# A change to a kernel

A Trainium2 kernel in Tile. Each change is traced through the code before it is run; then its result is given, and at the end why.

## The inputs

From the reference program:

~~~python
D_MODEL = 1024
BATCH = 1
SEQ = 512
DEPTH = 2
N_EVEN = (DEPTH + 1) // 2
N_ODD = DEPTH // 2
EPS = 1e-6
NEG_INF = -1e30
Q_BLOCK = 128
FOX_WIDTH = D_MODEL // 2
FOX_HEAD_DIM = 64
FOX_HEADS = FOX_WIDTH // FOX_HEAD_DIM
SC_WIDTH = D_MODEL - FOX_WIDTH
SC_GROUPS = SC_WIDTH // 64
SC_K = 3
AB_IN = 3 * FOX_WIDTH + FOX_HEADS + 3 * SC_WIDTH
LRU_WIDTH = D_MODEL
LRU_BW = 256
LRU_BLOCKS = LRU_WIDTH // LRU_BW
RG_CONV_K = 4
RG_C = 8.0
RG_MIN_RAD = 0.9
RG_MAX_RAD = 0.999
MEM_LEN = 256
MEM_HEADS = 4
MEM_HEAD_DIM = D_MODEL // MEM_HEADS
D_FF = ((8 * D_MODEL // 3 + 255) // 256) * 256
D_MIX = D_MODEL
POOL_WIDTH = D_MIX // 4
POOL_WINDOWS = (2, 4, 8, 16)
POOL_GROUP_DIM = POOL_WIDTH // len(POOL_WINDOWS)
NSA_WIDTH = D_MIX - POOL_WIDTH
N_Q_HEADS = 8
HEAD_DIM = NSA_WIDTH // N_Q_HEADS
N_KV_GROUPS = 2
HEADS_PER_GROUP = N_Q_HEADS // N_KV_GROUPS
KV_WIDTH = N_KV_GROUPS * HEAD_DIM
N_BRANCHES = 3
CMP_STRIDE = 16
CMP_BLOCK = 2 * CMP_STRIDE
SLC_BLOCK = 64
WINDOW = 512
def setup_inputs(seed=0):
    out = dict(first_inputs(seed))
    for name, value in second_inputs(seed + 1).items():
        if name != "x":
            out[name + "_2"] = value
    return out
def setup_inputs(seed=0):
    import zlib
    import numpy as np
    out = dict(_drawn_inputs(seed))
    spreads = {}
    factors = {'g_mix_post': 2.668,
     'g_cross_pre': 3.039,
     'g_cross_post': 2.722,
     'g_ffn_pre': 2.776,
     'g_ffn_post': 3.911,
     'c_conv_b': 3.164,
     'c_b_a': 39.359,
     'c_b_i': 8.0,
     'pool_scale_2': 22.623,
     'cmp_pos_k_2': 90.331,
     'cmp_k_w1_2': 2.841,
     'cmp_k_w2_2': 2.874,
     'cmp_pos_v_2': 33.072,
     'ln1_b_2': 3.445,
     'b_gate_2': 2.855}
    for name, (base, spread) in spreads.items():
        noise = np.random.default_rng([zlib.crc32(name.encode()), seed]).standard_normal(out[name].shape)
        drawn = base * np.exp(spread * noise) if base else spread * noise
        out[name] = jnp.asarray(drawn.astype(out[name].dtype))
    for name, factor in factors.items():
        out[name] = (out[name] * factor).astype(out[name].dtype)
    return out
~~~

## The kernel

This version passes the check below. Parts that the changes do not touch are left out, as marked.

~~~python
from contextlib import ExitStack
import numpy as np
import concourse.bass as bass
import concourse.tile as tile
from concourse import mybir
from concourse._compat import with_exitstack
F32 = mybir.dt.float32
F32R = mybir.dt.float32r
AF = mybir.ActivationFunctionType
OP = mybir.AluOpType
AX = mybir.AxisListType
P = 128
T = 512
NT = T // P
D = 1024
ND = D // P
# ... lines 17 to 22 left out
DFF = 2816
# ... lines 24 to 38 left out
ROWS = [((k * P, P, 0),) for k in range(ND)]
# ... lines 40 to 60 left out
        ent.append(((n,), ND, lambda i, n=n: _cols(i[n][0])))
# ... lines 62 to 69 left out
            ent.append(((n, l), HD2, lambda i, n=n, l=l: _rows(i[n][l])))
    q = np.arange(P)
    ent.append((("ident",), P, lambda i: np.eye(P, dtype=np.float32)))
    ent.append((("causal",), P, lambda i: np.where(q[:, None] >= q[None, :], 0.0, NEG).astype(np.float32)))
    ent.append((("hm8",), 8, lambda i: (q[:, None] % 32 == np.arange(8)[None, :]).astype(np.float32)))
    ent.append((("hm4",), 4, lambda i: np.where(q[:, None] // 32 == np.arange(4)[None, :], 0.5, 0.0).astype(np.float32)))
    win = np.where(q < 64, [[2], [8]], [[4], [16]]).astype(np.float32)
    ent.append((("invw",), 2, lambda i: (1.0 / win).T.astype(np.float32)))
    ent.append((("rc16",), 32, lambda i: (1.0 / np.minimum(np.arange(1, 17)[None, None, :], win.T[:, :, None])).reshape(P, 32).astype(np.float32)))
    t = np.arange(4)[None, :, None] * P + q[:, None, None]
    n = np.arange(32)[None, None, :]
    ok = ((16 * n + 31 <= t) & (n < 31)).reshape(P, P)
    ent.append((("cadd",), P, lambda i: np.where(ok, 0.0, NEG).astype(np.float32)))
    ent.append((("cmul",), P, lambda i: ok.astype(np.float32)))
    at, o = {}, 0
    for key, n, _ in ent:
        at[key] = (o, n)
        o += n
    return ent, at, o
def _kt(name, idx, rows, c0, cn):
    return tuple((name, idx, r, rn, c0, cn, 0, P * j) for j, (r, rn) in enumerate(rows))
def _full(k0, n, base=0, step=P):
    return [(base + (k0 + j) * step, step) for j in range(n)]
def _pieces(base, tile):
    return tuple((base + HD2 * s + f, n, r) for s, f, n, t, r in PACK if t == tile)
def _width(key):
    w = max(b[7] + b[5] for b in key)
    return w + (-w) % P if w < UNIT else w
def _pack(order, inp):
    out = np.zeros((len(order), P, UNIT), np.float32)
    for u, key in enumerate(order):
        for name, idx, r, rn, c, cn, to_r, to_c in key:
            out[u, to_r:to_r + rn, to_c:to_c + cn] = inp[name][idx][r:r + rn, c:c + cn]
    return out
class _Weights:
    def __init__(self, nc, pool, src, order, record):
        self.nc, self.pool, self.src, self.order, self.record = nc, pool, src, order, record
# ... lines 107 to 112 stand in the diff
        splits = min(splits, n, min(self.held, default=self.used) + WBUFS)
        loads = min(loads, n)
        while self.split < splits or (self.loaded < loads and self.loaded - self.split <= LOADS):
            if self.loaded < loads and self.loaded - self.split <= LOADS:
                i = self.loaded
                w = _width(self.order[i])
                s = pool.tile([P, UNIT], F32, tag="ws", bufs=LOADS + 1, name=f"ws{i}")
                nc.sync.dma_start(s[:, :w], self.src[i, :, :w])
                self.stage[i] = s
                self.loaded += 1
                continue
            i = self.split
            w = _width(self.order[i])
            s = self.stage.pop(i)
            h = pool.tile([P, UNIT], F32R, tag="wh", bufs=WBUFS, name=f"wh{i}")
            l = pool.tile([P, UNIT], F32R, tag="wl", bufs=WBUFS, name=f"wl{i}")
            nc.scalar.activation(h[:, :w], s[:, :w], AF.Copy)
            self.high.append((i, l[:, :w], s[:, :w], h[:, :w]))
            self.parts[i] = (h, l)
            self.split += 1
# ... lines 133 to 139 stand in the diff
            self._ahead(self.split + n + LOADS, self.split + n)
    def start(self):
        if not self.record:
            self._ahead(LOADS + 1, 0)
    def take(self, key, hold=False, ahead=AHEAD):
        i = self.used
        if hold:
            self.held.add(i)
        if self.record:
            self.order.append(key)
            self._ahead(i + 1, i + 1)
        else:
            assert self.order[i] == key, (i, key, self.order[i])
            self._low(i + ahead - 1)
            self._ahead(i + 1 + ahead + LOADS, i + 1 + ahead)
        self._low(i)
        self.used += 1
        self.behind()
        h, l = self.parts.pop(i)
        return (h, l, i) if hold else (h, l)
    def release(self, units):
        self.held -= {u[2] for u in units}
def _run_all(gen):
    try:
        while True:
            next(gen)
    except StopIteration as e:
        return e.value
def _weave(main, fill, rate):
    due = 0.0
    for _ in main:
        due += rate
        while due >= 1.0:
            due -= 1.0
            next(fill, None)
    for _ in fill:
        pass
class _Stages:
    def __init__(self):
        self.live = []
    def tick(self):
        self.live = [g for g in self.live if next(g, self) is not self]
    def add(self, gen):
        if next(gen, self) is not self:
            self.live.append(gen)
    def flush(self):
        while self.live:
            self.tick()
class _Group:
    def __init__(self, core, keysets, rhs, rows, parts):
        self.c, self.rhs, self.rows, self.parts, self.n = core, rhs, rows, parts, len(keysets)
        self.keys = list(zip(*keysets))
        self.at = [(i, j) for i, keys in enumerate(self.keys) for j in range(_width(keys[0]) // P)]
        self.units, self.pss = {}, None
    def step(self, part, k):
        c = self.c
        self.pss = self.pss or [c.ps() for _ in range(self.n)]
        i, j = self.at[k]
        several = len(self.parts) > 1
        if part == 0 and j == 0:
            self.units[i] = [c.W.take(key, True, 0 if several else AHEAD) for key in self.keys[i]]
        (t0, t1), r = self.parts[part], self.rows[k]
        b = [x[:, t0:t1] for x in self.rhs(k)]
        w = slice(P * j, P * j + P)
        for ps, u in zip(self.pss, self.units[i]):
            c.mm3(ps[:, t0:t1], (u[0][:r, w], u[1][:r, w]), b, k == 0, k == len(self.rows) - 1)
        if part == len(self.parts) - 1 and self.at[k + 1:k + 2] != [(i, j + 1)]:
            c.W.release(self.units.pop(i))
class _Products:
    def __init__(self, core, keys, rhs, rows, grouped):
        self.c, self.keys, self.rhs, self.rows, self.grouped = core, keys, rhs, rows, grouped
        self.done = 0
    def step(self):
        if self.done == 0:
            self.group = _Group(self.c, [self.keys(m) for m in range(self.grouped)], self.rhs, self.rows, ((0, T),))
        self.group.step(0, self.done)
        self.done += 1
    def early(self, chunks, there):
        c, behind = self.c, [None, None]
        for k in chunks + [None, None]:
            while k is not None and not there(k):
                yield "out"
# ... lines 222 to 228 stand in the diff
                yield "unit"
                self.step()
            behind = [k, last]
    def full(self):
        if self.grouped:
            while self.done < len(self.rows):
                self.step()
            yield from enumerate(self.group.pss)
        for m in range(self.grouped, ND - TAIL):
            yield m, _run_all(self.c.lin(self.keys(m), self.rhs, self.rows))
    def tail(self):
        c, tiles, K = self.c, {}, len(self.rows)
        for half, (t0, t1) in enumerate(HALVES):
            for m in range(ND - TAIL, ND):
                if half == 0:
                    tiles[m] = c.ps(), [c.W.take(key, True) for key in self.keys(m)]
                ps, units = tiles[m]
                at = [(u, slice(P * j, P * j + P)) for u, key in zip(units, self.keys(m)) for j in range(_width(key) // P)]
                for k in range(K):
                    (wh, wl, _), w = at[k]
                    r = self.rows[k]
                    c.mm3(ps[:, t0:t1], (wh[:r, w], wl[:r, w]), [x[:, t0:t1] for x in self.rhs(k)], k == 0, k == K - 1)
                if half == 1:
                    c.W.release(units)
                yield half, m, ps
class _Squares:
    def __init__(self, core):
        self.c, self.parts = core, None
    def add(self, m, src, t0, t1):
        c, act = self.c, self.c.nc.scalar.activation
        if self.parts is None:
            self.parts = [c.t("acc", 2), c.t("sq", 2)]
        if m in (0, ND - 1):
            act(self.parts[m > 0][:, t0:t1], src, AF.Square)
            return
        acc, sq = self.parts[0][:, t0:t1], c.t()[:, t0:t1]
        act(sq, src, AF.Square)
        c.nc.gpsimd.tensor_tensor(acc, acc, sq, op=OP.add)
class _Rms:
# ... lines 268 to 280 left out
        self.ps = self.c.ps()
# ... lines 282 to 287 left out
    def steps(self):
        c, nc, g = self.c, self.c.nc, self.g
        rest = None
        for half, (t0, t1) in enumerate(HALVES):
            for k in range(ND):
                x, t, hh = c.x[:, k, t0:t1], c.t()[:, t0:t1], c.hh[:, k, t0:t1]
# ... lines 294 to 296 left out
                c.hi(hh, x, 1.0 if g is None else g[:, k:k + 1])
# ... lines 298 to 303 left out
    def _low(self, k, t0, t1):
        c, nc, g = self.c, self.c.nc, self.g
        x, hh, hl = c.x[:, k, t0:t1], c.hh[:, k, t0:t1], c.hl[:, k, t0:t1]
        if g is None:
            c.lo(hl, x, hh)
            nc.gpsimd.tensor_scalar(x, x, ALPHA, 1.0, op0=OP.mult, op1=OP.mult)
        else:
            nc.vector.scalar_tensor_tensor(hl, x, g[:, k:k + 1], hh.bitcast(F32), op0=OP.mult, op1=OP.subtract)
            self.x2.add(k, x, t0, t1)
class _LayerNorm:
# ... lines 314 to 316 left out
    def tile(self, m, ps, t0, t1):
        c, nc = self.c, self.c.nc
        x, src = c.x[:, m, t0:t1], ps[:, t0:t1]
        if self.scale is None:
# ... lines 321 to 325 left out
        if m == 1:
# ... lines 327 to 329 left out
            for k in range(ND):
                on = nc.vector if k < 2 else nc.gpsimd
                on.tensor_tensor(c.x[:, k], c.x[:, k], shift, op=OP.subtract)
# ... lines 333 to 341 left out
        ps = self.ps = c.ps()
        c.compact(ps[:, :2], self.d, 2, 2 * half)
        c.compact(ps[:, 2:4], self.x2.parts, 2, 2 * half)
    def factors(self, half):
        c, nc, ps = self.c, self.c.nc, self.ps
# ... lines 347 to 350 left out
        nc.vector.tensor_tensor(v, e, v, op=OP.subtract)
# ... lines 352 to 356 left out
    def steps(self):
        c, nc = self.c, self.c.nc
        rest = None
        for half, (t0, t1) in enumerate(HALVES):
            R, C = self.RC[half][:, :HALF], self.RC[half][:, HALF:]
            for k in range(ND):
# ... lines 363 to 366 left out
                nc.vector.tensor_tensor(t, t, C, op=OP.subtract)
                nc.gpsimd.tensor_scalar(f, t, g, b, op0=OP.mult, op1=OP.add)
                if self.out is not None:
                    nc.sync.dma_start(self.out[k * P:(k + 1) * P, t0:t1], f)
                else:
                    nc.scalar.activation(c.hh[:, k, t0:t1], t, AF.Identity, scale=g, bias=b)
# ... lines 373 to 379 left out
    def _low(self, k, f, t0, t1):
        c = self.c
        c.lo(c.hl[:, k, t0:t1], f, c.hh[:, k, t0:t1])
        c.nc.gpsimd.tensor_scalar(c.x[:, k, t0:t1], f, ALPHA, 1.0, op0=OP.mult, op1=OP.mult)
class _Core:
    def __init__(self, ctx, tc, w, pv, ramp, xT, memT, out, order, record):
# ... lines 386 to 388 left out
        _, at, npv = _params()
        const = ctx.enter_context(tc.tile_pool(name="const", bufs=1))
        main = ctx.enter_context(tc.tile_pool(name="main", bufs=1))
        wpool = ctx.enter_context(tc.tile_pool(name="weights", bufs=1))
        self.tmp = ctx.enter_context(tc.tile_pool(name="tmp", bufs=1))
        self.psum = ctx.enter_context(tc.tile_pool(name="psum", bufs=1, space=bass.MemoryType.PSUM))
        ctx.enter_context(tc.manual_schedule())
        self.x = main.tile([P, ND, T], F32, name="x")
        self.hh = main.tile([P, ND, T], F32R, name="hh")
        self.hl = main.tile([P, ND, T], F32R, name="hl")
# ... lines 399 to 403 left out
        self.W = _Weights(nc, wpool, w, order, record)
        self.bg = _Stages()
        self.W.behind = self.bg.tick
# ... lines 407 to 410 left out
        self.W.start()
# ... lines 412 to 429 left out
    def ps(self, tag="ps"):
        return self.psum.tile([P, T], F32, tag=tag, bufs=6 if tag == "ps" else 2, name=tag)
    def lo(self, out, src, hi):
        self.nc.vector.tensor_tensor(out, src, hi.bitcast(F32), op=OP.subtract)
    def hi(self, out, src, scale=1.0):
        self.nc.scalar.activation(out, src, AF.Copy, scale=scale)
    def split(self, h, l, src):
        self.hi(h, src)
        self.lo(l, src, h)
    def cut(self, k):
        self.W.boost()
        self.split(self.hh[:, k], self.hl[:, k], self.y[:, k])
# ... lines 442 to 444 left out
        mm(ps, ah, bh, start=start, stop=False)
        mm(ps, ah, bl, start=False, stop=False)
        mm(ps, al, bh, start=False, stop=stop)
    def h(self, k, rows=P, c0=0, c1=T):
        return self.hh[:rows, k, c0:c1], self.hl[:rows, k, c0:c1]
    def lin(self, keys, rhs, rows, M=P, N=T, tag="ps"):
        ps = None
        k, K = 0, len(rows)
        for key in keys:
            yield "unit"
            ps = ps or self.ps(tag)
            wh, wl = self.W.take(key)
# ... lines 457 to 474 left out
        ps = self.ps("Y")[:, :d.shape[-1]]
        self.nc.tensor.matmul(ps, self.ones, d, start=True, stop=True)
# ... lines 477 to 479 left out
    def compact(self, ps, accs, n, j0=0):
# ... lines 481 to 490 left out
        ps = self.ps("Y")
        self.compact(ps, accs, n)
        return self.rpow(ps, n)
    def factor(self, sums, products):
        next(products)
        next(products)
        r = self.rstd(sums)
        d = self.diag(r, NT)
        ps = _run_all(products)
        return ps, r, self.spread(d)
    def keep(self, ps, w=T, tag="R", bufs=2):
# ... lines 502 to 504 left out
    def prenorm(self, g):
        sums = _Squares(self)
        for c in range(ND):
            x = self.x[:, c]
            self.hi(self.hh[:, c], x, g[:, c:c + 1])
            self.nc.vector.scalar_tensor_tensor(self.hl[:, c], x, g[:, c:c + 1], self.hh[:, c].bitcast(F32),
                                                op0=OP.mult, op1=OP.subtract)
            sums.add(c, x, 0, T)
        return sums.parts
    def join(self, products, post, first, hooks={}):
        for m, ps in products.full():
# ... lines 516 to 518 left out
        tail = products.tail()
# ... lines 520 to 525 left out
        def advance(n):
            nonlocal done
            while done < n:
                next(steps)
                self.W.boost()
                done += 1
        for j, (_, m, ps) in enumerate(tail):
            advance(J["pre"][j])
            post.tile(m, ps, HALF, T)
            self.W.boost(J['boost'])
# ... lines 536 to 541 left out
        if first is None:
# ... lines 543 to 557 left out
    def out(self, name, idx, rows, order, rhs=None, grouped=GROUPED):
        keys = lambda m: [tuple((name, idx, r, n, m * P, P, to, P * j) for j, k in enumerate(order[k0:k0 + 4])
                                for r, n, to in rows[k]) for k0 in (0, 4)]
        return _Products(self, keys, rhs or (lambda k: self.h(order[k])), [P] * ND, grouped)
    def ffn_keys(self, l, gate, up, j):
        return [self.lin_keys(name, l, c0 + j * P) for name, c0 in (gate, up)]
    def ffn(self, l, gate, up, down, first, sums, done, post, nxt):
        nc = self.nc
        def hidden(pg, pu, hh, hl, R):
            th, a, b = self.t(), self.t(), self.t()
            g = pg
            if R is not None:
# ... lines 570 to 575 left out
            yield
            if R is not None:
                nc.vector.tensor_tensor(b, b, R, op=OP.mult)
            self.hi(hh, b)
            yield
            self.lo(hl, b, hh)
        R = None
        with self.tc.tile_pool(name="ffn", bufs=1) as pool:
            for p, (j0, n) in enumerate(PARTS):
                hh = pool.tile([P, 8, T], F32R, tag="hidh", name=f"hidh{p}")
                hl = pool.tile([P, 8, T], F32R, tag="hidl", name=f"hidl{p}")
                rows = [P] * ND
                tiles = [keys for j in range(n) for keys in self.ffn_keys(l, gate, up, j0 + j)]
                if sums is not None and p == 0:
                    ps, _, R = self.factor(sums, self.lin(tiles[4], self.h, rows))
                    first, R = first + [ps], self.keep(R)
                for j in range(n):
                    pg, pu = (first.pop(0) if first else _run_all(self.lin(tiles[2 * j + i], self.h, rows)) for i in range(2))
                    self.bg.add(hidden(pg, pu, hh[:, j], hl[:, j], R))
                self.bg.flush()
                keys = lambda m: [_kt(down, l, _full(j0 + k0, min(4, n - k0)), m * P, P) for k0 in range(0, n, 4)]
                rhs = lambda k: (hh[:, k], hl[:, k])
                if p < len(PARTS) - 1:
                    for m in range(ND):
                        done(m, p, _run_all(self.lin(keys(m), rhs, [P] * n)))
            return self.join(_Products(self, keys, rhs, [P] * n, 0), post, nxt)
    def ffn1(self, l, first, state, post, nxt):
        nc = self.nc
        def done(m, p, ps):
            y = self.y[:, m]
            if p == 0:
                nc.scalar.activation(y, ps, AF.Copy, scale=0.5)
            else:
                nc.vector.scalar_tensor_tensor(y, ps, 0.5, y, op0=OP.mult, op1=OP.add)
        return self.ffn(l, ("w_ffn_gu", 0), ("w_ffn_gu", DFF), "w_ffn_down", first, state, done, post, nxt)
    def ffn2(self, l, n, first, post, nxt):
        def done(m, p, ps):
# ... lines 613 to 619 stand in the diff
    def __init__(self, gen):
        self.gen, self.due = gen, 0.0
        self.kind = next(gen, None)
    def step(self):
        self.kind = next(self.gen, None)
    def units(self):
        while self.due >= 1.0 and self.kind == "unit":
            self.due -= 1.0
            self.step()
    def finish(self):
        while self.kind:
            self.step()
def _pipe(jobs, ready=lambda n: None, fills=()):
    live, n = [], 0
    jobs = list(jobs)
    while n < len(jobs) or live:
        work = []
        for fill, due in fills:
            fill.due += due(n)
            if fill.kind == "out":
                work.append((OUT, fill.step))
            work.append((FILL, fill.units))
        if n < len(jobs):
            ready(n)
            live.append(jobs[n])
        for job in list(live):
            now = next(job, None)
            if now is None:
                live.remove(job)
            else:
                work += now
        for _, f in sorted(work, key=lambda w: w[0]):
            f()
        n += 1
class _Attention:
    def __init__(self, core, pool, stride, chunks, probs=5):
        self.c, self.pool, self.stride, self.chunks, self.probs = core, pool, stride, chunks, probs
    def tile(self, scores, i, n, turned, gate=None, last=None, aside=lambda: None):
        c, nc = self.c, self.c.nc
        m, z, r = c.s(1), c.s(1), c.s(1)
        box = {}
        def start():
            box["s"] = scores()
        def largest():
            nc.vector.tensor_reduce(m, box["s"][:, :n], axis=AX.X, op=OP.max, negate=True)
            aside()
        def exp():
            p = box["p"] = self.pool.tile([P, n], F32, tag=f"p{n}" if self.chunks == 2 else "p",
                                              bufs=self.probs, name="p")
            nc.scalar.activation(p, box["s"][:, :n], AF.Exp, bias=m, accum_out=z)
# ... lines 670 to 678 stand in the diff
                nc.tensor.transpose(ps[:, k * P:(k + 1) * P], box["p"][:, k * P:(k + 1) * P], c.ident)
        def high():
            if not turned:
                w = self.stride * (self.chunks - 1) + T
                turned[:] = [self.pool.tile([P, w], F32R, tag=f"pt{x}", name=f"pt{x}") for x in "hl"]
            box["src"] = box["t"][:, :n].rearrange("p (k q) -> p k q", q=P)
            box["view"] = []
            for pt in turned:
                base = pt[:, i * P:i * P + P]
                box["view"].append(bass.AP(tensor=base.tensor, offset=base.offset,
                                           ap=[base.ap[0], [self.stride, n // P], [1, P]]))
            nc.scalar.activation(box["view"][0], box["src"], AF.Copy)
        yield [(SCORES, start)]
        yield [(MAX, largest), (EXP, exp)]
        yield [(FACTOR, factor)]
        for _ in range(self.probs - 4):
            yield []
        yield [(TURN, turn)]
        yield [(HIGH, high), (LOW, lambda: c.lo(box["view"][1], box["src"], box["view"][0]))]
        if last is not None:
            values, take = last
            yield [(VALUES, values)]
            yield [(AFTER, take)]
    def keys(self, turned, k, q0):
        o = self.stride * k
        return [pt[:, o + q0:o + T] for pt in turned]
def log1p_exp(c, out, e, s2):
    nc = c.nc
    nc.vector.tensor_scalar(out, e, 2.0, None, op0=OP.add)
    nc.vector.reciprocal(out, out)
    nc.vector.tensor_tensor(out, out, e, op=OP.mult)
    nc.vector.tensor_tensor(s2, out, out, op=OP.mult)
    nc.vector.tensor_scalar(e, s2, 2.0 / 17, None, op0=OP.mult)
    yield
    for n in (15, 13, 11, 9, 7, 5, 3):
        nc.vector.scalar_tensor_tensor(e, e, 2.0 / n, s2, op0=OP.add, op1=OP.mult)
    yield
    nc.vector.scalar_tensor_tensor(out, e, 2.0, out, op0=OP.add, op1=OP.mult)
def fox(c, state):
    nc = c.nc
    name = "ab_w_in"
    with c.tc.tile_pool(name="fox", bufs=1) as pool:
        vh = pool.tile([P, NT, FOXW], F32R, name="vh")
        vl = pool.tile([P, NT, FOXW], F32R, name="vl")
        kz = [[[pool.tile([P, T], F32R, name=f"kz{i}{a}{x}") for x in "hl"] for a in "ab"] for i in range(2)]
# ... lines 724 to 733 left out
        fh, fl = c.W.take(tuple((name, 0, k * P, P, f0, 8, 0, 8 * k) for k in range(ND)))
        for k in range(ND):
            wh, wl = c.W.take(((name, 0, k * P, P, 2 * FOXW, FOXW, 0, 0),))
# ... lines 737 to 740 left out
        def forget():
# ... lines 742 to 760 left out
            nc.vector.tensor_tensor(z, z, a, op=OP.subtract)
# ... lines 762 to 772 left out
            nc.vector.tensor_tensor(nmov[32:64], stat[32:64].bitcast(F32), ps[32:64], op=OP.subtract)
            nc.gpsimd.memset(nmov[64:], 1.0)
            nc.vector.tensor_tensor(stat[96:], ps[96:], stat[96:].bitcast(F32), op=OP.subtract)
            nc.gpsimd.memset(stat[:64].bitcast(F32), 1.0)
        c.bg.add(forget())
        ps, r, R = c.factor(state, c.lin(c.lin_keys(name, 0, 0), c.h, rows))
# ... lines 779 to 781 left out
        for t in range(NT):
            c.hi(vh[:, t], pv[t], r[:, t:t + 1])
            nc.vector.scalar_tensor_tensor(vl[:, t], pv[t], r[:, t:t + 1], vh[:, t].bitcast(F32),
                                           op0=OP.mult, op1=OP.subtract)
        q = {}
        state_ = {"pairs": 0}
        def project(p, ps=None):
            if ps is None:
# ... lines 790 to 793 left out
            q[p] = [pool.tile([P, T], F32R, tag=f"q{x}", bufs=2, name=f"q{x}") for x in "hl"]
            c.split(q[p][0], q[p][1], t)
# ... lines 796 to 799 left out
            for a in range(2):
                h, l = kz[p % 2][a]
                half = slice(64 * a, 64 * a + 64)
                c.split(h[half], l[half], t[half])
# ... lines 804 to 827 left out
        def filling():
# ... lines 829 to 831 left out
            yield from products.early(order[:-1], taken.__contains__)
        order, taken = [4, 5, 6, 7, 0, 1, 2, 3], {4, 5, 6, 7}
        products = c.out("ab_w_out", 0, ROWS, order)
# ... lines 835 to 837 left out
        at = _Attention(c, pool, 384, NT, 4)
# ... lines 839 to 876 left out
        c.cut(3)
        fill.finish()
    return products
class _Memory:
    def __init__(self, c, l, pool):
# ... lines 882 to 884 left out
        self.h = [pool.tile([P, ND, MEM], F32R, name=f"mem{x}") for x in "hl"]
        src = c.memT.rearrange("(c p) t -> p c t", p=P)
        acc = pool.tile([P, MEM], F32, name="macc")
        for k in range(ND):
# ... lines 889 to 892 left out
            nc.vector.scalar_tensor_tensor(self.h[1][:, k], m, g[:, k:k + 1], self.h[0][:, k].bitcast(F32),
                                           op0=OP.mult, op1=OP.subtract)
# ... lines 895 to 912 left out
    def project(self, h):
# ... lines 914 to 916 left out
        for m in range(2):
            k = 0
            for key in c.lin_keys("w_xkv", self.l, h * 256 + m * P):
                yield "unit"
                wh, wl = c.W.take(key)
# ... lines 922 to 927 left out
        for k0 in range(0, ND, 2):
            yield "unit"
            pv = pv or [c.ps(), c.ps()]
            wh, wl = c.W.take(tuple(("w_xkv", self.l, (k0 + j) * P, P, D + h * 256, 256, 0, 256 * j) for j in range(2)))
# ... lines 932 to 938 left out
    def take_k(self, h):
        c, nc = self.c, self.c.nc
        pk, ts = self.raw[h][0], []
        self.k[h] = [self.pool.tile([P, 2, MEM], F32R, tag=f"k{x}", bufs=2, name=f"k{x}") for x in "hl"]
# ... lines 943 to 948 left out
        for m in range(2):
            c.lo(self.k[h][1][:, m], ts[m], self.k[h][0][:, m])
    def take_v(self, h):
        c, nc = self.c, self.c.nc
        pv = self.raw.pop(h)[1]
        self.v[h] = [self.pool.tile([P, 2, MEM], F32R, tag=f"v{x}", bufs=2, name=f"v{x}") for x in "hl"]
# ... lines 955 to 958 left out
        for t in range(2):
            nc.vector.scalar_tensor_tensor(vl[:, t], pv[t][:, :MEM], self.rk[:, t:t + 1], vh[:, t].bitcast(F32),
                                           op0=OP.mult, op1=OP.subtract)
def cross(c, l, mem, first, state, pool):
# ... lines 963 to 966 left out
    def keep_q(h, m, ps, low):
        if m == 0:
            q[h] = [pool.tile([P, 2, T], F32R, tag=f"q{x}", bufs=2, name=f"q{x}") for x in "hl"]
        qh, ql = (x[:, m] for x in q[h])
        t = c.t()
        nc.vector.tensor_tensor(t, ps, Rs, op=OP.mult)
        c.hi(qh, t)
        yield
        low.tensor_tensor(ql, t, qh.bitcast(F32), op=OP.subtract)
    def between(products):
        yield
        next(products)
        yield
        next(products)
        next(products)
# ... lines 982 to 986 left out
    for j, ps in enumerate(first):
# ... lines 988 to 993 left out
    products = c.out("w_xo", l, ROWS, list(range(ND)))
    done = {"h": 1}
    def filling():
# ... lines 997 to 1009 left out
        yield from products.early([0, 1, 2, 3, 4, 5], taken.__contains__)
    at = _Attention(c, pool, T, 2)
# ... lines 1012 to 1042 left out
    fill.due = 2.0
    _pipe(jobs, ready, [(fill, lambda n: 2.0 if n < 5 else 2.4 if n < 15 else 0.6 if n < 24 else 0)])
    for k in range(6, ND):
        c.cut(k)
    fill.finish()
    return products
def rglru(c, first, state):
    nc = c.nc
    rows = [P] * ND
    with c.tc.tile_pool(name="lru", bufs=1) as pool:
# ... lines 1053 to 1073 left out
        def convolve(m, ps):
            b, j = divmod(m, 2)
            if j == 0:
                us[b] = [pool.tile([P, 2, T], F32R, tag=f"u{x}", bufs=2, name=f"u{x}") for x in "hl"]
# ... lines 1078 to 1089 left out
            on = nc.gpsimd if m < 6 else nc.vector
            on.tensor_tensor(us[b][1][:, j], v, us[b][0][:, j].bitcast(F32), op=OP.subtract)
        def gates(b):
            th = {}
            for n in ("c_w_a", "c_w_i"):
                key = tuple((n, (0, b), k * P, P, m * P, P, 0, (2 * m + k) * P) for m in range(2) for k in range(2))
                wh, wl = c.W.take(key)
# ... lines 1097 to 1101 left out
            def chain():
                for m in range(2):
                    o = 2 * b + m
                    for n, bias, to in (("c_w_a", ba, tt), ("c_w_i", bi, g)):
                        x = to[o] = pool.tile([P, T], F32, tag="tt" if to is tt else "g", bufs=5, name="gate")
# ... lines 1107 to 1115 left out
                for o in (2 * b, 2 * b + 1):
                    nc.vector.tensor_scalar(tt[o], tt[o], -1e-30, -1.0 / 16, op0=OP.min, op1=OP.mult)
                    nc.vector.scalar_tensor_tensor(g[o], a[o], 1.0, g[o], op0=OP.add, op1=OP.mult)
                if b == 0:
                    return
                yield
                batch = range(4) if b == 1 else range(2 * b, 2 * b + 2)
                for o in batch:
                    nc.scalar.activation(tt[o], tt[o], AF.Sqrt)
                for o in batch:
                    yield
                    nc.vector.tensor_tensor(g[o], g[o], tt[o], op=OP.mult)
                    nc.vector.tensor_tensor_scan(tt[o], a[o], g[o], 0.0, op0=OP.mult, op1=OP.add)
                    if b == 1:
                        nc.gpsimd.tensor_tensor(c.y[:, o], c.y[:, o], tt[o], op=OP.mult)
            c.bg.add(chain())
        def gate(m, ps, later=0):
            v = c.y[:, m]
            nc.vector.tensor_tensor(v, ps, R, op=OP.mult)
            for _ in range(later + 1):
                yield
            s = c.t()
            nc.scalar.activation(s, v, AF.Square, scale=GELU_C ** 0.5)
            yield
            nc.vector.scalar_tensor_tensor(s, s, 1.0, v, op0=OP.add, op1=OP.mult)
            yield
            nc.scalar.activation(s, s, AF.Tanh, scale=GELU_S)
            yield
            nc.vector.scalar_tensor_tensor(v, s, 1.0, v, op0=OP.add, op1=OP.mult)
        c.bg.add(factors())
        ps, _, R = c.factor(state, c.lin(c.lin_keys("c_w_in", 0, D), c.h, rows))
        R = c.keep(R)
        for m in range(4):
            c.bg.add(gate(m, first[m], 3 * m))
        for m in range(ND):
            c.bg.add(convolve(m, ps if m == 0 else project(D, m)))
            if m in (3, 5, 7):
                gates(m // 2 - 1)
# ... lines 1154 to 1160 stand in the diff
                for k in range(2):
                    c.split(pre[0][0][:, k], pre[0][1][:, k], c.y[:, k])
# ... lines 1163 to 1169 stand in the diff
        part(2)
        products.step()
        part(3)
        last(4)
        products.step()
        pre.clear()
        c.bg.tick()
        last(5)
        c.bg.tick()
        products.step()
        c.bg.tick()
        last(6)
        c.bg.flush()
        products.step()
        last(7)
        products.step()
        part(0)
        part(1)
    return products
def nsa(c, l, first, post, nxt):
    nc = c.nc
    name = "w_in_2"
    rows = [P] * ND
    H = slice(0, HD2)
    scale = HD2 ** -0.5
    with c.tc.tile_pool(name="nsa", bufs=1) as pool:
        pair = lambda shape, n: [pool.tile(shape, F32R, name=f"{n}{x}") for x in "hl"]
        ks, kw = pair([P, 2, 32 + T], "ks"), pair([P, 2, T], "kw")
        v = pair([P, NT, 384], "v")
        vc = [pair([P, NT, HD2], f"vc{g}") for g in range(2)]
        gates = pool.tile([P, NT, 24], F32, name="gates")
        hg = [pool.tile([P, 2, 32], F32, name=f"hg{j}") for j in range(2)]
        for x in hg:
            nc.gpsimd.memset(x, 0.0)
        products = c.out("w_out_2", l, [_pieces(256 + 4 * HD2 * g, t) for g in range(2) for t in range(3)]
                         + [((0, P, 0),), ((P, P, 0),)], [6, 7, 0, 1, 2, 3, 4, 5])
        q = {}
        def keep(t, ps=None):
            if ps is None:
                ps = yield from c.lin(c.packed(name, l, SW, t), c.h, rows)
            to = [([x[f:f + n, s % 2, 32:] for x in ks] if s < 2 else [x[f:f + n, s % 2] for x in kw], ps[r:r + n])
                  for s, f, n, u, r in PACK if u == t]
            def take():
                yield
                for (h, lw), src in to:
                    c.hi(h, src)
                yield
                for (h, lw), src in to:
                    c.lo(lw, src, h)
            c.bg.add(take())
        def queries(j):
            g, t = divmod(j, 3)
            cols = [256 + HD2 * (4 * g + s) for s in range(4)]
            ps = yield from c.lin(c.packed(name, l, cols, t), c.h, rows, tag="Y")
            yield "out"
            to = []
            for s, f, n, u, r in PACK:
                if u == t:
                    h = 4 * g + s
                    if h not in q:
                        q[h] = [pool.tile([P, T], F32R, tag=f"q{x}", bufs=3, name=f"q{x}") for x in "hl"]
# ... lines 1231 to 1236 stand in the diff
            raw, ab, done = c.y, ({}, {}), []
            for s, f, n, t, r in PACK:
                nc.scalar.activation(raw[f:f + n, s], first[t][r:r + n], AF.Copy)
            def block(j, ab, pos, half):
                t = c.t()[H, :496].rearrange("p (l n) -> p l n", n=31)
                s = raw[H, j].rearrange("p (n l) -> p l n", l=16)[:, :, half:half + 31]
                ps = pos[H, 16 * half:16 * half + 16, None].to_broadcast([HD2, 16, 31])
                nc.vector.tensor_tensor(t, s, ps, op=OP.add)
                yield
                g = j % 2
                h, lw = (x[H, :, 31 * g:31 * g + 31] for x in ab[half])
                c.hi(h, t)
                yield
                c.lo(lw, t, h)
            def blocks(kv, half):
                pos = c.pv(("cmp_pos_k_2", "cmp_pos_v_2")[kv], l)
                ab[kv][half] = [cmp.tile([P, 16, 62], F32R, tag=f"b{half}{x}", name=f"b{half}{x}") for x in "hl"]
                for g in range(2):
                    c.bg.add(block(2 * kv + g, ab[kv], pos, half))
            def compress(kv, n, then):
                ps = c.ps()
                for l0 in range(0, 32, 4):
                    yield "unit"
                    wh, wl = c.W.take(_kt(n, l, _full(l0, 4, 0, HD2), 0, HD2))
                    for i in range(l0, l0 + 4):
                        w = slice(P * (i - l0), P * (i - l0) + HD2)
                        c.mm3(ps[:62, :HD2], [x[H, i % 16] for x in ab[kv][i // 16]], (wh[H, w], wl[H, w]), i == 0, i == 31)
                    if l0 % 16 == 12 and kv == 0:
                        blocks(1, l0 // 16)
                c.bg.add(gelu(ps[:62, :HD2], hg[kv], then))
            def gelu(x, to, then):
                s, th, y = (c.t()[:62, :HD2] for _ in range(3))
                yield
                nc.scalar.activation(s, x, AF.Square, scale=GELU_C ** 0.5)
                yield
                nc.vector.scalar_tensor_tensor(s, s, 1.0, x, op0=OP.add, op1=OP.mult)
                yield
                nc.scalar.activation(th, s, AF.Tanh, scale=GELU_S)
# ... lines 1275 to 1285 left out
            def keys_out(hg):
# ... lines 1287 to 1293 left out
                nc.vector.scalar_tensor_tensor(ks[1][H, :, :32], src, 0.5, ks[0][H, :, :32].bitcast(F32),
                                               op0=OP.mult, op1=OP.subtract)
                done.append(True)
            def values_out(hg):
# ... lines 1298 to 1303 left out
                for low in range(2):
                    for g in range(2):
                        for b in range(4):
                            w = c.pv("hm4")[:, b:b + 1]
                            s = ps[:, HD2 * g:HD2 * g + HD2]
                            if low:
                                nc.vector.scalar_tensor_tensor(vc[g][1][:, b], s, w, vc[g][0][:, b].bitcast(F32),
                                                               op0=OP.mult, op1=OP.subtract)
# ... lines 1312 to 1314 left out
            def values(t, ps):
# ... lines 1316 to 1319 left out
                c.lo(v[1][:, t], ps[:, :384], v[0][:, t])
# ... lines 1321 to 1323 left out
            def pool_sums(m, ps):
# ... lines 1325 to 1331 left out
                for w, part in ((1, 0), (2, 64)) if m == 0 else ((1, 0), (2, 0), (4, 0), (8, 64)):
                    yield
                    src, dst = z[cur], z[1 - cur]
                    r = slice(part, P)
                    nc.vector.tensor_tensor(dst[r, 16:], src[r, 16:], src[r, 16 - w:16 + T - w], op=OP.add)
                    if part:
                        nc.vector.tensor_copy(dst[:part, 16:], src[:part, 16:])
# ... lines 1339 to 1342 left out
                nc.vector.scalar_tensor_tensor(d, win, c.pv("invw")[:, m:m + 1], u, op0=OP.mult, op1=OP.subtract)
                nc.vector.tensor_tensor(d[:, :16], win[:, :16], c.pv("rc16")[:, 16 * m:16 * m + 16], op=OP.mult)
                nc.vector.tensor_tensor(d[:, :16], d[:, :16], u[:, :16], op=OP.subtract)
                yield
                dd = [cmp.tile([P, T], F32R, tag=f"d{x}", name=f"d{x}") for x in "hl"]
                c.hi(dd[0], d)
                yield
                c.lo(dd[1], d, dd[0])
# ... lines 1351 to 1355 left out
            def mix(m):
                wh, wl = c.W.take(tuple(("pool_w_2", (l, 2 * m + i), 0, 64, 0, 64, 64 * i, 64 * i) for i in range(2)))
# ... lines 1358 to 1371 left out
            for k in range(ND):
                wh, wl = c.W.take(((name, l, k * P, P, 1600, 192, 0, 0), (name, l, k * P, P, 1984, 192, 0, 192),
# ... lines 1374 to 1385 left out
        with c.tc.tile_pool(name="attend", bufs=1) as ap:
# ... lines 1387 to 1389 left out
            def job(h, b, i):
# ... lines 1391 to 1429 left out
                gate = gates[:, i, 3 * h + br:3 * h + br + 1]
                return at.tile(scores, i, n, turned, gate, (values, take) if i == NT - 1 else None, aside)
            def compressed(h):
                g = h // 4
                m, z = c.s(4), c.s(4)
                bc = lambda x: x[:, :, None].to_broadcast([P, NT, 32])
                pc = [ap.tile([P, P], F32R, tag=f"pc{x}", bufs=2, name=f"pc{x}") for x in "hl"]
                box = {}
                def largest():
                    e = box["e"] = es[h]
                    box["f"] = e.rearrange("p t n -> p (t n)")
                    nc.vector.tensor_reduce(m, e, axis=AX.X, op=OP.max)
                    nc.vector.tensor_tensor(e, e, bc(m), op=OP.subtract)
                def factor():
                    e = box["e"]
                    nc.vector.tensor_tensor(box["f"], box["f"], c.pv("cmul"), op=OP.mult)
                    nc.vector.tensor_reduce(z, e, axis=AX.X, op=OP.add)
                    nc.vector.tensor_scalar(z, z, 1e-30, None, op0=OP.max)
                    nc.vector.reciprocal(z, z)
                    nc.vector.tensor_tensor(z, z, gates[:, :, 3 * h], op=OP.mult)
                    nc.vector.tensor_tensor(e, e, bc(z), op=OP.mult)
                def turn():
                    box["t"] = c.ps()[:, :P]
                    nc.tensor.transpose(box["t"], box["f"], c.ident)
                def values():
                    for i in range(NT):
                        c.mm3(yp[h][H, i * P:i * P + P], [x[:, i] for x in vc[g]], pc, False, False)
                yield [(MAX, largest)]
                yield []
                yield [(EXP, lambda: nc.scalar.activation(box["f"], box["f"], AF.Exp))]
                yield []
                yield [(AFTER, factor)]
                yield []
                yield [(TURN, turn)]
                yield [(HIGH, lambda: c.hi(pc[0], box["t"])), (LOW, lambda: c.lo(pc[1], box["t"], pc[0]))]
                yield [(VALUES, values)]
            jobs = []
            for h in range(8):
                s, w = ([job(h, b, i) for i in range(NT)] for b in "sw")
                jobs += s + [compressed(h)] + w + [iter(())]
            def filling():
                for j in range(1, 6):
# ... lines 1472 to 1481 stand in the diff
def _program(c, stages):
    pv = c.pv
    kinds = [("fox", 0), ("cross", 0), ("ffn1", 0), ("rglru", 1), ("cross", 1), ("ffn1", 1)]
    kinds += [(n, l) for l in range(DEPTH) for n in ("ffn2a", "nsa", "ffn2b")]
    kinds = kinds[:stages]
    def first(i):
        if i + 1 >= len(kinds):
            return None
        kind, l = kinds[i + 1]
        lin = c.lin_keys
        if kind == "cross":
            return [lin("w_xq", l, m * P) for m in range(4)]
        if kind == "rglru":
            return [lin("c_w_in", 0, m * P) for m in range(4)]
        if kind == "nsa":
            return [c.packed("w_in_2", l, KV, t) for t in range(3)] + [c.packed("w_in_2", l, SW, 0)]
        gate, up = (("w_ffn_gu", 0), ("w_ffn_gu", DFF)) if kind == "ffn1" else (
            (f"ffn{1 + (kind == 'ffn2b')}_w_{n}_2", 0) for n in ("gate", "up"))
        return [keys for j in range(2) for keys in c.ffn_keys(l, gate, up, j)]
    state, pss = c.prenorm(pv("g_mix_pre", 0)), None
    pools = ExitStack()
    for i, (kind, l) in enumerate(kinds):
        end = i == len(kinds) - 1
        if kind in ("fox", "rglru"):
            products = fox(c, state) if kind == "fox" else rglru(c, pss, state)
            pool = pools.enter_context(c.tc.tile_pool(name="cross", bufs=1))
            mem = _Memory(c, l, pool)
            post = _Rms(c, pv("g_mix_post", l), pv("g_cross_pre", l))
            pss = c.join(products, post, first(i), {4: mem.sums, 5: mem.factors})
        elif kind == "cross":
            products = cross(c, l, mem, pss, state, pool)
            pools.close()
            post = _Rms(c, pv("g_cross_post", l), pv("g_ffn_pre", l))
            pss = c.join(products, post, first(i))
        elif kind == "ffn1":
            post = _Rms(c, pv("g_ffn_post", l), None if l else pv("g_mix_pre", 1), True)
            pss = c.ffn1(l, pss, state, post, first(i))
        else:
            n = {"ffn2a": 1, "nsa": 2, "ffn2b": 3}[kind]
            post = _LayerNorm(c, pv(f"ln{n}_g_2", l), pv(f"ln{n}_b_2", l), None if n == 2 else 0.25,
                              c.out_ap if end and stages is None else None)
# ... lines 1523 to 1527 left out
    if stages is not None:
# ... lines 1529 to 1549 left out
    ent, at, npv = _params()
# ... lines 1551 to 1563 left out
~~~

## The check

Each version is built for the chip and then run in the instruction-level simulator with its race detector on. The run must end, and the outputs must be finite and agree with the reference within bounds. A version can fail by a data race, a semaphore race, a deadlock, NaN or inf, wrong values, a read of memory that it has not written, or a refusal by the build. The simulator fills memory that was never written with NaN and refuses most reads of bytes that still belong to an earlier tile. Tile gives a tile its slot at its first write; tiles of one tag take their slots in the order in which the code first writes them, while other ready work may be reordered; a deadlock over slots is found when the kernel is built.

## Change 1, to the kernel above

~~~diff
--- before.py
+++ after.py
@@ -107,6 +107,7 @@
         self.loaded, self.split, self.used = 0, 0, 0
         self.stage, self.parts, self.high, self.held = {}, {}, [], set()
         self.behind = lambda: None
+        self.on = nc.vector
     def _ahead(self, loads, splits):
         nc, pool = self.nc, self.pool
         n = len(self.order)
@@ -133,7 +134,7 @@
     def _low(self, upto):
         while self.high and self.high[0][0] <= upto:
             _, l, s, h = self.high.pop(0)
-            self.nc.vector.tensor_tensor(l, s, h.bitcast(F32), op=OP.subtract)
+            self.on.tensor_tensor(l, s, h.bitcast(F32), op=OP.subtract)
     def boost(self, n=1):
         if not self.record:
             self._low(self.split - 1)
@@ -222,7 +223,7 @@
             yield "out"
             last, ready = behind
             if last is not None:
-                c.lo(c.hl[:, last], c.y[:, last], c.hh[:, last])
+                c.nc.gpsimd.tensor_tensor(c.hl[:, last], c.y[:, last], c.hh[:, last].bitcast(F32), op=OP.subtract)
             if k is not None:
                 c.hi(c.hh[:, k], c.y[:, k])
             if ready is not None:
@@ -613,7 +614,7 @@
             x = self.x[:, m]
             self.nc.vector.scalar_tensor_tensor(x, ps, 0.25, x, op0=OP.mult, op1=OP.add)
         return self.ffn(l, (f"ffn{n}_w_gate_2", 0), (f"ffn{n}_w_up_2", 0), f"ffn{n}_w_down_2", first, None, done, post, nxt)
-TURN, SCORES, VALUES, FILL = 0, 1, 2, 3
+SCORES, TURN, VALUES, FILL = 0, 1, 2, 3
 HIGH, EXP = 0, 1
 MAX, FACTOR, LOW, AFTER, OUT = 0, 1, 2, 3, 4
 class _Fill:
@@ -670,9 +671,7 @@
         def factor():
             p = box["p"]
             nc.vector.reciprocal(r, z)
-            if gate is not None:
-                nc.vector.tensor_tensor(r, r, gate, op=OP.mult)
-            nc.gpsimd.tensor_scalar(p, p, r, 1.0, op0=OP.mult, op1=OP.mult)
+            nc.gpsimd.tensor_scalar(p, p, r, 1.0 if gate is None else gate, op0=OP.mult, op1=OP.mult)
         def turn():
             ps = box["t"] = c.ps()
             for k in range(n // P):
@@ -1154,7 +1153,7 @@
         pre = {}
         def rhs(k):
             return [x[:, k] for x in pre[0]] if k < 2 and pre else c.h(k)
-        products = c.out("c_w_out", 0, ROWS, list(range(ND)), rhs, 4)
+        products = c.out("c_w_out", 0, ROWS, list(range(ND)), rhs, 3)
         for m in range(4, ND):
             if m == ND - 1:
                 pre[0] = [pool.tile([P, 2, T], F32R, tag=f"u{x}", bufs=2, name=f"u{x}") for x in "hl"]
@@ -1163,7 +1162,7 @@
             c.bg.add(gate(m, project(0, m)))
             if m == 4:
                 gates(3)
-        part = lambda k: c.split(c.hh[:, k], c.hl[:, k], c.y[:, k])
+        part = c.cut
         def last(k):
             nc.vector.tensor_tensor(c.y[:, k], c.y[:, k], tt[k], op=OP.mult)
             part(k)
@@ -1231,6 +1230,7 @@
                     to.append(([x[f:f + n] for x in q[h]], ps[r:r + n]))
             for (h, lw), src in to:
                 c.hi(h, src, scale)
+            yield "out"
             for (h, lw), src in to:
                 nc.vector.scalar_tensor_tensor(lw, src, scale, h.bitcast(F32), op0=OP.mult, op1=OP.subtract)
         with c.tc.tile_pool(name="cmp", bufs=1) as cmp:
@@ -1472,10 +1472,12 @@
                     yield from queries(j)
                 yield from products.early([6, 7, 0, 1, 2, 3, 4], taken.__contains__)
             qs = _Fill(filling())
-            due = lambda n: n % 5 == 3 and n < 80 and n not in (18, 23)
+            due = lambda n: n % 5 == 3 and n < 80 and n not in (23,)
             qs.due = 1.0
             qs.units()
+            c.W.on = nc.gpsimd
             _pipe(jobs, lambda n: c.bg.tick() if n < 10 else c.bg.flush(), [(qs, due)])
+            c.W.on = nc.vector
             c.cut(5)
             qs.finish()
         return c.join(products, post, nxt)
~~~

### Trace

1. Hunks in order.
- `_Weights.__init__`: new attribute `self.on = nc.vector`.
- `_Weights._low`: the subtraction filling `wl` from `ws` and `wh` (all SBUF) runs on `self.on`.
- `early`: the low part of `hl[:, last]` moves from Vector to GpSimd.
- Keys: SCORES becomes 0 and TURN 1, in the number space `_pipe` sorts by.
- `factor`: the gate multiply of `r` goes; `gate` becomes the second scalar of the GpSimd instruction.
- `rglru`: grouped 4 becomes 3; `part` becomes `c.cut`, which adds `W.boost()`.
- `queries`: a `yield "out"` between high and low parts of `q`.
- nsa `due`: n=18 is no longer skipped; `c.W.on` is GpSimd during `_pipe`.

2. `_low` on GpSimd. Are the operands legal? `l`, `s`, `h` come from `pool.tile` in the weights pool, opened without a PSUM space. `us[b][1]`, also F32R, is already a GpSimd output in `convolve`. The PSUM page bars GpSimd from PSUM only. Vector and GpSimd may block each other with two SBUF inputs, which costs time. The low part is emitted by `self._low(i)` before `take` returns the pair, so every matmul still follows it. `c.W.on = nc.vector` stands before `c.cut(5)`. The attribute exists from construction, also while recording.

3. Queue cycle through GpSimd? In nsa a weight low waits for its stage DMA and its ScalarE copy. The copy waits for a `wh` slot, limited by `min(self.held, default=self.used) + WBUFS`, so the unit it replaces has its matmuls emitted earlier. GpSimd work emitted earlier includes `factor` on `p`, which depends on EXP. Those dependences point backwards in the code; nothing circular appears.

4. `early`. Iterations with chunks 6, 7, 0: the first writes `hh[6]`; the second writes `hl[6]` on GpSimd from `y[6]` and `hh[6]`, then `hh[7]`; the third does `hl[7]` and then the "unit" and `step()` for 6. `hl[6]` is written before `step` reads it. `y`, `hh`, `hl` are indexed as SBUF main tensors; `hh` and `hl` are shown in `main`, the declaration of `y` is left out, but GpSimd already multiplies into `c.y` in `chain`. Tile adds the cross-engine waits.

5. `factor`. With a gate: `tensor_scalar(p, p, r, gate, mult, mult)`. `r` is `c.s(1)`; `gate` is `gates[:, i, 3h+br:3h+br+1]`, a [P, 1] view of an F32 SBUF tile. Two pointer scalars of one dtype are what the Trainium skill asks of the Vector engine ("scalar operands"); for GpSimd it does not say. `LayerNorm.steps` already passes `g, b` as two scalars to `nc.gpsimd.tensor_scalar`, the same form in code that builds. (p·r)·gate replaces p·(r·gate): a rounding difference. Without a gate, 1.0 is passed as before.

6. Order inside `_pipe`. Keys now: 0 holds SCORES, HIGH, MAX; 1 holds TURN, EXP, FACTOR; 2 VALUES, LOW; 3 FILL, AFTER; 4 OUT. With probs=5, at trip n: job n scores, n-1 MAX/EXP, n-2 FACTOR, n-4 TURN, n-5 HIGH/LOW, n-6 VALUES, n-7 AFTER. Does any reader precede its writer? TURN of n-4 reads `p` written at n-3 and scaled at n-2. HIGH reads a `t` from the trip before. LOW (2) follows HIGH (0). VALUES reads `turned` from the trip before. None does.

7. PSUM slots for tag "ps", six. Previously SCORES of n came after EXP of n-1 (older job, same key). Now SCORES and TURN both precede it: in emission order s(n-1), t(n-5), s(n), t(n-4) are open together, four instead of three, and in nsa trip 10h+7 the compressed turn makes five, plus the group's tiles. Could TensorE then wait for ever? What frees s(n-1) is MAX and EXP; what frees the old `t` is HIGH and LOW. They stand on ScalarE and VectorE, and nothing before them in those queues within the trip reads this trip's SCORES or TURN. So the slots free without TensorE moving. What TensorE itself holds includes s(n), t(n-4), perhaps one compressed turn, and the group. `GROUPED` is left out; the old code had the same set.

8. Correction to step 7: that argument needs work on other engines to go on while a slot is awaited. The body of `manual_schedule` is not visible. This leaves a residual deadlock risk.

9. `queries` and `due`. Taking two units for each `packed` list (four of eight chunks per unit, as in `out`; `packed` is left out): `qs.due = 1.0` does the first key of j=1. n=3: second key, "out"; n=4 high; n=5 low. Head 1 scores start at n=10. j=2: keys n=8, 13; high 14; low 15; head 2 starts at 20. j=3: keys 18, 28 (23 skipped); high 29; low 30; head 4 starts at 40. j=4: 33, 38; high 39, low 40; head 5 at 50. j=5: 43, 48; high 49, low 50; head 6 at 60. Head 4 does not need j=4 if PACK puts its 96 rows in the first tile (left out). The low part is always written before the first read.

10. Do the earlier writes overrun `q` with bufs=3? q3 at n=14 needs q0, last scored at n=8. j=3 at n=29 opens q4 and q5, replacing q1 (last 18) and q2 (last 28). q6 at 39 replaces q3 (last 38); q7 at 49 replaces q4 (last 48). Each fits, by a single trip.

11. Tag "Y", two slots. yp[h] runs from trip 10h+9 to 10h+15. Query tiles run to 5, then 8–15, 18–30, 33–40, 43–50. At 29–30: j=3 and yp[2]; yp[1] ended at 25. At 49–50: j=5 and yp[4]. Never three.

12. `queries(0)` must be driven somewhere in lines left out. A driver that runs it to exhaustion or by kind tolerates one more yield; a fixed count of `next` would leave `ql` unwritten. The place is not printed.

13. `rglru`. With grouped=3, `full` takes m from 3 through `lin`, `enumerate(self.group.pss)` gives 0–2; every column is covered. `step` holds three units instead of four. Weight order is recorded anew. `part(2)` boosts: `_low(self.split - 1)` then `_ahead`, bounded by `min(held) + WBUFS`; at the first cut no `wh` of the group is held, later `min(held)` caps it while units of the group are held. `pre[0]` still serves k<2 until `pre.clear()`, with `step` for k=0 and 1 before it: after `part(2)` and after `last(4)`. `part(0)` and `part(1)` write `hh` after the last printed step.

14. Weighing: operands are legal, arithmetic equal, every reader follows its writer on the visible schedule. The riskiest new access is the low half of `q` written one trip later, closed by the trips of step 9 and the slot count of step 10. What remains is slot pressure under the new SCORES/TURN order and the unseen driver of `queries(0)`. The forecast is a pass.

Verdict before the run: it passes the check (chance of passing: 77 in 100).

### Result

The version passed the check.

## Why change 1 passed

A near version deadlocked:

~~~text
DeadlockException: Deadlock detected!
Tile ws710_20251 (needed by I-20252, InstDMACopy from kernel.py::120) is waiting for a slot of tag 'ws' of pool 'weights' (bufs=3); all of that tag's slots are held by ws707_19846, ws708_19985, ws709_20112.
Tile qh_19757 (needed by I-19760, InstActivation from kernel.py::435) is waiting for a slot of tag 'qh' (without tag= or offset=, a tile's tag is its name) of pool 'nsa' (bufs=3); all of that tag's slots are held by qh_19208, qh_19489, qh_19755.
[cut]
~~~

From that version to this one:

~~~diff
--- before.py
+++ after.py
@@ -108,4 +108,5 @@
         self.stage, self.parts, self.high, self.held = {}, {}, [], set()
         self.behind = lambda: None
+        self.on = nc.vector
     def _ahead(self, loads, splits):
         nc, pool = self.nc, self.pool
@@ -134,5 +135,5 @@
         while self.high and self.high[0][0] <= upto:
             _, l, s, h = self.high.pop(0)
-            self.nc.vector.tensor_tensor(l, s, h.bitcast(F32), op=OP.subtract)
+            self.on.tensor_tensor(l, s, h.bitcast(F32), op=OP.subtract)
     def boost(self, n=1):
         if not self.record:
@@ -223,5 +224,5 @@
             last, ready = behind
             if last is not None:
-                c.lo(c.hl[:, last], c.y[:, last], c.hh[:, last])
+                c.nc.gpsimd.tensor_tensor(c.hl[:, last], c.y[:, last], c.hh[:, last].bitcast(F32), op=OP.subtract)
             if k is not None:
                 c.hi(c.hh[:, k], c.y[:, k])
@@ -614,5 +615,5 @@
             self.nc.vector.scalar_tensor_tensor(x, ps, 0.25, x, op0=OP.mult, op1=OP.add)
         return self.ffn(l, (f"ffn{n}_w_gate_2", 0), (f"ffn{n}_w_up_2", 0), f"ffn{n}_w_down_2", first, None, done, post, nxt)
-TURN, SCORES, VALUES, FILL = 0, 1, 2, 3
+SCORES, TURN, VALUES, FILL = 0, 1, 2, 3
 HIGH, EXP = 0, 1
 MAX, FACTOR, LOW, AFTER, OUT = 0, 1, 2, 3, 4
@@ -671,7 +672,5 @@
             p = box["p"]
             nc.vector.reciprocal(r, z)
-            if gate is not None:
-                nc.vector.tensor_tensor(r, r, gate, op=OP.mult)
-            nc.gpsimd.tensor_scalar(p, p, r, 1.0, op0=OP.mult, op1=OP.mult)
+            nc.gpsimd.tensor_scalar(p, p, r, 1.0 if gate is None else gate, op0=OP.mult, op1=OP.mult)
         def turn():
             ps = box["t"] = c.ps()
@@ -1474,8 +1473,10 @@
                 yield from products.early([6, 7, 0, 1, 2, 3, 4], taken.__contains__)
             qs = _Fill(filling())
-            due = lambda n: n % 5 == 4 and n < 80 and n not in (18, 23)
+            due = lambda n: n % 5 == 3 and n < 80 and n not in (23,)
             qs.due = 1.0
             qs.units()
+            c.W.on = nc.gpsimd
             _pipe(jobs, lambda n: c.bg.tick() if n < 10 else c.bg.flush(), [(qs, due)])
+            c.W.on = nc.vector
             c.cut(5)
             qs.finish()
~~~

The tightest place is the three-slot `q` tag in nsa. Each head has ten jobs, so its last scores come at trip 10h+8: `q1` is needed to 18, `q2` to 28. Taking two units per query product, `due` fires for j=3 at 18 and 28. `c.hi` then writes at 29, after the last scores of both old tiles. `n not in (23,)` keeps it right: without the skip, the second unit would fall at 23 and the write at 24.

The near version has `n % 5 == 4 and n < 80 and n not in (18, 23)`. Neither excluded number leaves remainder 4, so its skips are inert. Its j=3 units fall at 19 and 24, with the write at 25, ahead of three score jobs of head 2 (26 to 28). The blocked copy is on ScalarE; those scores need PSUM slots that ScalarE's EXP helps free, and weight copies sit behind it too. That matches the message: an `InstActivation` waits for `qh_19757`, beside the just-allocated holder `qh_19755`, and `ws710` waits for stages. That these are `q5` and `q4` is likely, not named. The rule is from the message: a tile waits while all its tag's slots are held. The code sets the order. The other differing hunks do not move this write.

The trace in hindsight. The forecast was right, and step 10 decided it: `q1` (last 18) and `q2` (last 28) are replaced at 29.

Step 7 is false: "in nsa trip 10h+7 the compressed turn makes five". The compressed job starts at 10h+4 and turns at its seventh yield, trip 10h+10; the five meet at 10h+11.

Step 10's "Each fits, by a single trip" is false for `q3` (14 against 8, six trips) and `q4` (29 against 18, eleven); it holds for `q5`, `q6`, `q7`.

Steps 9 and 10 rested on the unprinted `packed` and `PACK`, step 12 on the unseen driver of `queries(0)`, step 8 on the unseen scheduler. The pass settles the deadlock doubt and the `queries(0)` doubt for the simulator. The chip was not run.

To carry over. When a change moves the trips at which a fill writes tiles of a small tag, compute for each new tile the write trip and the last read trip of the tile it replaces, and check that every excluded trip number can still occur under the new remainder.
